# A change to a kernel

A Trainium2 kernel in Tile. Each change is traced through the code before it is run; then its result is given, and at the end why.

## The inputs

From the reference program:

~~~python
D_MODEL = 1024
BATCH = 1
SEQ = 2048
DEPTH = 1
CTX_LEN = 256
GRID_W = 64
RET_W = D_MODEL // 2
RET_HEADS = 4
RET_HEAD_DIM = RET_W // RET_HEADS
FOURIER_W = D_MODEL - RET_W
FOURIER_GROUPS = 4
FOURIER_GROUP_DIM = FOURIER_W // FOURIER_GROUPS
MIX_W = RET_W + FOURIER_W
IN_W = 4 * RET_W + FOURIER_W
D_FF = ((8 * D_MODEL // 3 + 127) // 128) * 128
CONV_WIDTH = 3
CHUNK = 128
ROPE_BASE = 10000.0
NORM_EPS = 1e-6
N_MOD = 6
kernel_name = "hybrid_retention_fourier_convffn_dit"
_drawn_inputs = setup_inputs
def setup_inputs(seed: int = 0) -> dict:
    key = jax.random.key(seed)
    ks = jax.random.split(key, 20)
    nrm = lambda k, shape, s: jax.random.normal(k, shape, jnp.float32) * s
    base = 1.0 - 2.0 ** (-5.0 - jnp.arange(RET_HEADS, dtype=jnp.float32))
    logit = jnp.log(base / (1.0 - base))
    return {
        "x": nrm(ks[0], (BATCH, SEQ, D_MODEL), 1.0),
        "c": nrm(ks[1], (BATCH, D_MODEL), 1.0),
        "ctx": nrm(ks[2], (BATCH, CTX_LEN, D_MODEL), 1.0),
        "c_ctx": nrm(ks[3], (D_MODEL,), 1.0),
        "w_ada": nrm(ks[4], (DEPTH, D_MODEL, N_MOD * D_MODEL), D_MODEL ** -0.5),
        "b_ada": nrm(ks[5], (DEPTH, N_MOD * D_MODEL), 0.02),
        "g_mix_pre": 1.0 + nrm(ks[6], (DEPTH, D_MODEL), 0.05),
        "g_mix_post": 1.0 + nrm(ks[7], (DEPTH, D_MODEL), 0.05),
        "g_ffn_pre": 1.0 + nrm(ks[8], (DEPTH, D_MODEL), 0.05),
        "g_ffn_post": 1.0 + nrm(ks[9], (DEPTH, D_MODEL), 0.05),
        "w_in": nrm(ks[10], (DEPTH, D_MODEL, IN_W), D_MODEL ** -0.5),
        "ret_decay_fwd": logit[None] + nrm(ks[11], (DEPTH, RET_HEADS), 0.1),
        "ret_decay_bwd": logit[None] + nrm(ks[12], (DEPTH, RET_HEADS), 0.1),
        "w_out": nrm(ks[13], (DEPTH, MIX_W, D_MODEL), MIX_W ** -0.5),
        "w_up": nrm(ks[14], (DEPTH, D_MODEL, 2 * D_FF), D_MODEL ** -0.5),
        "conv_w": nrm(ks[15], (DEPTH, CONV_WIDTH, 2 * D_FF), CONV_WIDTH ** -0.5),
        "conv_b": nrm(ks[16], (DEPTH, 2 * D_FF), 0.02),
        "w_down": nrm(ks[17], (DEPTH, D_FF, D_MODEL), D_FF ** -0.5),
    }
def setup_inputs(seed=0):
    import zlib
    import numpy as np
    out = dict(_drawn_inputs(seed))
    spreads = {}
    factors = {'conv_b': 5.375}
    for name, (base, spread) in spreads.items():
        noise = np.random.default_rng([zlib.crc32(name.encode()), seed]).standard_normal(out[name].shape)
        drawn = base * np.exp(spread * noise) if base else spread * noise
        out[name] = __import__('jax').numpy.asarray(drawn.astype(out[name].dtype))
    for name, factor in factors.items():
        out[name] = (out[name] * factor).astype(out[name].dtype)
    return out
~~~

## The kernel

This version passes the check below. Parts that the changes do not touch are left out, as marked.

~~~python
import math
from contextlib import ExitStack
import numpy as np
import concourse.bass as bass
import concourse.tile as tile
from concourse import mybir
from concourse.masks import make_identity
F32 = mybir.dt.float32
F32R = mybir.dt.float32r
AF = mybir.ActivationFunctionType
ALU = mybir.AluOpType
P = 128
NT = 2048
D = 1024
KT = 8
NB = 4
TB = 512
H = 4
DFF = 2816
NJ = 22
EPS = 1e-6
KS = 128.0 ** -0.5
NPAGE = 38
QL1 = 0.5
KSTEP, QSTEP, ZSTEP = 4, 2, 5
NLATE = 2
AHEAD = 3
NADA = 4
ZADA = 12; NADA = 6;ZADA=12
PSUM = bass.MemoryType.PSUM
DRAM = bass.MemoryType.DRAM
def kern(tc, A, out):
    nc = tc.nc
    with ExitStack() as es:
        def pool(stack, name, bufs=1):
            return stack.enter_context(tc.tile_pool(name=name, bufs=bufs, reuse_waits="tile"))
        cp = pool(es, "const")
        bigp = pool(es, "big", NPAGE)
        psp = es.enter_context(tc.tile_pool(name="ps", bufs=6, space=PSUM))
        dp = es.enter_context(tc.tile_pool(name="scr", bufs=1, space=DRAM))
        def page(shape, dtype, name):
            return bigp.tile(shape, dtype, tag="big", name=name)
        def pst(shape, name):
            return psp.tile(shape, F32, tag="ps", name=name)
        def pmt(shape, name):
            return psp.tile(shape, F32, tag="pm", name=name, bufs=2)
        def cst(shape, name, p=cp):
            return p.tile(shape, F32, tag=name, name=name)
        def split(hi, lo, src):
            nc.scalar.copy(hi, src)
            nc.vector.tensor_tensor(lo, src, hi.bitcast(F32), op=ALU.subtract)
        def mm(ps, l, r, start, stop):
            nc.tensor.matmul(ps, l, r, start=start, stop=stop)
        def mm3(ps, lhi, llo, rhi, rlo, start, stop):
            nc.tensor.matmul(ps, lhi, rhi, start=start, stop=False)
            nc.tensor.matmul(ps, lhi, rlo, start=False, stop=False)
            nc.tensor.matmul(ps, llo, rhi, start=False, stop=stop)
        cc = cst([P, KT, 2], "cc")
        nc.sync.dma_start(cc, A["cc"])
# ... lines 60 to 72 left out
        HP = [[None] * NB for _ in range(KT)]
        vscr = [dp.tile([H, P, 4, P], F32, tag=f"vscr{b}", name=f"vscr{b}") for b in range(NB)]
        rscr = [[dp.tile([P, TB], F32, tag=f"rscr{h}_{b}", name=f"rscr{h}_{b}") for b in range(NB)] for h in range(H)]
        x2scr = [[dp.tile([P, TB], F32, tag=f"x2_{k}_{b}", name=f"x2_{k}_{b}") for b in range(NB)] for k in range(KT)]
        sini = dp.tile([P, 2, H, P], F32, tag="sini", name="sini")
        wfs = dp.tile([P, KT, 516], F32, tag="wfs", name="wfs")
        fscr = [dp.tile([P, KT, TB], F32, tag=f"fscr{ty}", name=f"fscr{ty}") for ty in range(4)]
        wdec = dp.tile([8 * P], F32, tag="wdec", name="wdec")
        def rpow(o, src, n, scale, p):
            t = p.tile([P, 8], F32, tag="rp", name="rp", bufs=2)
            nc.vector.tensor_scalar(t[:, 0:n], src, scale, EPS, ALU.mult, ALU.add)
            nc.gpsimd.tensor_tensor(o, t[:, 0:n], mhalf[:, 0:n], op=ALU.pow)
        def bcast_row(tmp, rp, rc, n, name, tag="rr"):
            dg = tmp([P, n, P], "dg")
            nc.vector.tensor_tensor(dg, ident.unsqueeze(1).to_broadcast([P, n, P]),
                                    rc.unsqueeze(2).to_broadcast([P, n, P]), op=ALU.mult)
            pb = pmt([P, n * P], "pb")
            mm(pb, ones, dg.rearrange("p a b -> p (a b)"), True, True)
            rr = rp.tile([P, n * P], F32, tag=tag, name="rr_" + name)
            nc.scalar.copy(rr, pb)
            return rr
        def sq_add(tmp, acc, src, first):
            if first:
                nc.scalar.activation(acc, src, AF.Square)
            else:
                s = tmp(list(src.shape), "sq")
                nc.scalar.activation(s, src, AF.Square)
                nc.gpsimd.tensor_tensor(acc, acc, s, op=ALU.add)
        def sum_cols(acc, o, n, p):
            pc = pmt([P, 4], "pc")
            for i in range(n):
                mm(pc[:, i:i + 1], acc[:, i * P:(i + 1) * P], ones[:, 0:1], True, True)
            rpow(o, pc[:, 0:n], n, 1.0 / D, p)
        def hpages(tmp, src, rrow, acol, bcol, hi, lo):
            t = tmp(list(rrow.shape), "hp")
            nc.vector.scalar_tensor_tensor(t, src, acol, rrow, ALU.mult, ALU.mult)
            nc.scalar.activation(hi, t, AF.Identity, bias=bcol)
            nc.vector.scalar_tensor_tensor(lo, t, bcol, hi.bitcast(F32), ALU.add, ALU.subtract)
# ... lines 111 to 113 left out
        def small(shape, name):
            return pa.tile(shape, F32, tag=name, name=name, bufs=2)
        def strip_loader(p, nsp):
            def load_strip(src, name):
                raw = p.tile([P, KT, P], F32, tag="sr", name="sr_" + name, bufs=1)
                nc.sync.dma_start(raw, src)
                sp = p.tile([P, 2, KT, P], F32R, tag="sp", name="sp_" + name, bufs=nsp)
                split(sp[:, 0], sp[:, 1], raw)
                return sp
            return load_strip
        def strip_gen(ps, sp, rhs):
            for kt in range(KT):
                rh, rl = rhs(kt)
                mm3(ps, sp[:, 0, kt, :], sp[:, 1, kt, :], rh, rl, kt == 0, kt == KT - 1)
                yield 0.65
        with ExitStack() as e1:
            pv = pool(e1, "pv")
            def t2(shape, name):
                return pv.tile(shape, F32, tag="xt", name=name, bufs=12)
            def tq(shape, name):
                return pv.tile(shape, F32, tag="tq", name=name, bufs=3)
            def tv(shape, name):
                return pv.tile(shape, F32, tag="vt", name=name, bufs=2)
# ... lines 137 to 159 left out
            def ecol(k, h):
                return EXT[:, 4 * k + h:4 * k + h + 1]
# ... lines 162 to 169 left out
            def ada_load(nq):
                ws = []
                for k in range(4):
                    w = page([P, 2, TB], F32, f"wada{nq}_{k}")
                    nc.sync.dma_start(w, A["wadaA"][nq, k])
                    ws += [w[:, 0], w[:, 1]]
                return ws
            def ada_sum(ws):
                av = pv.tile([P, 2, TB], F32, tag="wv", name="av", bufs=2)
                for kt in range(KT):
                    for i in range(2):
                        if kt == 0:
                            nc.vector.tensor_scalar(av[:, i], ws[kt], cs[:, kt, i:i + 1], None, ALU.mult)
                        else:
                            nc.vector.scalar_tensor_tensor(av[:, i], ws[kt], cs[:, kt, i:i + 1], av[:, i], ALU.mult, ALU.add)
                return [(sel[:, i, :], av[:, i]) for i in range(2)]
            def ada_cols(nq, prods):
                pr = pst([32, TB], "pada")
                for k, (l, r) in enumerate(prods):
                    mm(pr, l, r, k == 0, k == len(prods) - 1)
                rw = tv([32, TB], f"rows{nq}")
                nc.scalar.copy(rw, pr)
                for nb in range(4):
                    mm(pad[:, 4 * nq + nb, :], rw[:, nb * P:(nb + 1) * P], ident[0:32, 0:2], True, True)
            cw32 = [cs32[:, kt, :] for kt in range(KT)]
            av3 = ada_sum(ada_load(3))
# ... lines 196 to 206 left out
            acc = pv.tile([P, TB], F32, tag="acc", name="acc")
# ... lines 208 to 222 left out
            for k in range(4):
                w = page([P, 2, TB], F32, f"wvr{k}")
                nc.sync.dma_start(w, A["w_v"][2 * k:2 * k + 2].rearrange("k p t -> p k t"))
                wvr.append(w)
            av1 = ada_sum(w1)
            rcc = small([P, 4], "rc")
# ... lines 229 to 231 left out
            WV = []
            for kt in range(KT):
                w = page([P, 2, TB], F32R, f"wv{kt}") if kt < 6 else \
                    pv.tile([P, 2, TB], F32R, tag="wv", name=f"wv{kt}", bufs=2)
                src = wvr[kt // 2][:, kt % 2, :]
                nc.scalar.copy(w[:, 0], src)
                nc.vector.tensor_tensor(w[:, 1], src, w[:, 0].bitcast(F32), op=ALU.subtract)
                WV.append(w)
            ada_cols(1, av1)
            nc.vector.tensor_tensor(modA, pad, bada[:, 0:16].unsqueeze(2).to_broadcast([P, 16, 2]), op=ALU.add)
            nc.vector.scalar_tensor_tensor(a1, modA[:, 8:16, :], 1.0, gs[:, 0, :].unsqueeze(2).to_broadcast([P, KT, 2]), ALU.add, ALU.mult)
            hc = []
            for kt in range(KT):
                if kt % 2 == 0:
                    pg = page([P, 2, 2, 256], F32R, f"hc{kt}")
                hpages(tq, cx[kt], rrc, a1[:, kt, 1:2], modA[:, kt, 1:2], pg[:, kt % 2, 0], pg[:, kt % 2, 1])
                hc.append(pg[:, kt % 2])
            def v_product(hp, ch, name, vtile):
                ps = pst([P, TB], "psv")
                for kt in range(KT):
                    hh = hp(kt)
                    mm3(ps, hh[:, 0, ch * P:(ch + 1) * P], hh[:, 1, ch * P:(ch + 1) * P],
                        WV[kt][:, 0], WV[kt][:, 1], kt == 0, kt == KT - 1)
                vt = vtile([P, TB], name)
                nc.scalar.copy(vt, ps)
                return vt
            def x_squares(b):
                xs = []
                acc = pv.tile([P, TB], F32, tag="acc", name="acc")
                for kt in range(KT):
                    xt = t2([P, TB], "xt")
                    nc.sync.dma_start(xt, A["xT"][kt, :, b * TB:(b + 1) * TB])
                    sq_add(tq, acc, xt, kt == 0)
                    xs.append(xt)
                return xs, acc
            def x_rows(acc, b):
                rc = small([P, 4], "rc")
                sum_cols(acc, rc, 4, pa)
                return bcast_row(tq, pv, rc, 4, f"x{b}", "rrx")
            xs, xacc = x_squares(0)
            wkr = []
            for k in range(4):
                w = page([P, 2, TB], F32, f"wkr{k}")
                nc.sync.dma_start(w, A["w_kr"][2 * k:2 * k + 2].rearrange("k p t -> p k t"))
                wkr.append(w)
            def ctx_product(ch, Wt):
                ps = pst([P, TB], "psc")
                for kt in range(KT):
                    hh = hc[kt]
                    mm3(ps, hh[:, 0, ch * P:(ch + 1) * P], hh[:, 1, ch * P:(ch + 1) * P],
                        Wt[kt][:, 0], Wt[kt][:, 1], kt == 0, kt == KT - 1)
                return ps
# ... lines 284 to 287 left out
            WK = []
            for kt in range(KT):
# ... lines 290 to 292 left out
                (nc.gpsimd if kt % 2 else nc.vector).tensor_tensor(w[:, 1], src, w[:, 0].bitcast(F32), op=ALU.subtract)
                WK.append(w)
            kz = [page([P, 2, TB], F32, f"kz{d}") for d in range(2)]
            for ch in range(2):
# ... lines 297 to 317 left out
            for b in range(NB):
# ... lines 319 to 324 left out
                for ch in range(4):
                    if ch == 3 and b + 1 < NB:
                        rr = x_rows(xacc, b + 1)
                    vt = v_product(lambda kt: HP[kt][b], ch, "vt", tv)
                    nc.sync.dma_start(vscr[b][:, :, ch, :].rearrange("h m e -> m h e"),
                                      vt.rearrange("m (h e) -> m h e", h=H))
        def ada_gen(hcs, wtile, atile):
            def load(hc, k):
                w = wtile([P, 2, 256], "ada")
                nc.sync.dma_start(w, A["wadaB"][hc, :, 2 * k:2 * k + 2, :])
                return w
# ... lines 336 to 338 left out
            for i, (hc, k) in enumerate(todo):
# ... lines 340 to 352 left out
                if k == 3:
                    pc = pmt([P, 2], "pcol")
                    for n in range(2):
                        mm(pc[:, n:n + 1], acc[:, n * P:(n + 1) * P], ones[:, 0:1], True, True)
                    nc.vector.tensor_tensor(modB[:, 2 * hc:2 * hc + 2], pc, bada[:, 16 + 2 * hc:18 + 2 * hc], op=ALU.add)
                    yield
        pA = pool(ph1, "pA")
        def tg(p, tag, bufs):
            return lambda shape, name: p.tile(shape, F32, tag=tag, name=name, bufs=bufs)
        tvb, tqq, tc_ = tg(pA, "vb", 2), tg(pA, "qq", 6), tg(pA, "cc", 3)
        e5 = pA.tile([P, 2, KT], F32R, tag="e5", name="e5")
        with ExitStack() as e1:
# ... lines 365 to 367 left out
            def hrhs(b):
                return lambda kt: (HP[kt][b][:, 0], HP[kt][b][:, 1])
            def rope(ps, dst, b):
                def rw(i):
                    return rpt[:, i, 8 * b:8 * b + 8].unsqueeze(2).to_broadcast([P, 8, 64])
                def cl(i):
                    return rpt[:, i, 32:96].unsqueeze(1).to_broadcast([P, 8, 64])
                def v3(t):
                    return t.rearrange("p (r w) -> p r w", w=64)
# ... lines 377 to 384 left out
            def v_load(h, b):
                vb = tvb([P, 4, P], "vb")
                nc.sync.dma_start(vb, vscr[b][h])
                return vb
            wrt = pb.tile([P, 130], F32, tag="wrt", name="wrt")
            nc.sync.dma_start(wrt[:, 0:129], A["chtab"])
            def wf_prep(g):
                raw = pb.tile([P, KT, P], F32, tag="sr", name=f"wft{g}")
                nc.sync.dma_start(raw, A["w_fT"][g].rearrange("c (d k) -> c d k", d=KT))
                for d0 in range(0, KT, 3):
                    nd = min(3, KT - d0)
                    ps = pst([P, 3, 129], "pswf")
                    for i in range(nd):
                        mm(ps[:, i, :], raw[:, d0 + i, :], wrt[:, 0:129], True, True)
                    t = tc_([P, 3, 129], "wfo")
                    nc.scalar.copy(t[:, 0:nd], ps[:, 0:nd])
# ... lines 401 to 405 left out
            def k_strip(o, b):
                if b == 0:
                    o.kTp, o.SP = [], []
                    o.spk = load_strip(A["w_k"][o.h], f"k{o.h}")
                if b % 2 == 0:
                    o.kTp.append(page([P, 1024], F32, f"kT{o.h}_{b}"))
                if b == 1:
                    o.spq = load_strip(A["w_q"][o.h], f"q{o.h}")
                ps = pst([P, TB], "psk")
                yield from strip_gen(ps, o.spk, hrhs(b))
                rope(ps, o.kT(b), b)
            def k_core(o, b):
                h = o.h
                if b == 0:
                    o.SP.append(page([P, 4, 2, P], F32, f"S{h}_0"))
                    nc.sync.dma_start(o.S(0, 0), sini[:, 0, h, :])
                    o.xi = pA.tile([P, P], F32, tag="xi", name="xi")
                    r0 = wdec[2 * h * P:(2 * h + 1) * P]
                    nc.sync.dma_start(o.xi, bass.AP(tensor=r0.tensor, offset=r0.offset, ap=[[1, P], [1, P]]))
                if b < 3:
                    o.SP.append(page([P, 4, 2, P], F32, f"S{h}_{b + 1}"))
                if b == 2:
                    nc.sync.dma_start(o.S(15, 1), sini[:, 1, h, :])
# ... lines 429 to 437 left out
                for i2 in range(2):
                    pk = pst([P, 2, 2, P], "pkv")
                    for q in range(2):
                        i = 2 * i2 + q
                        n = 4 * b + i
                        if n < 15:
                            mm(pk[:, q, 0], kzf[:, i], vb[:, i], True, True)
                        if n > 0:
                            mm(pk[:, q, 1], kzb[:, i], vb[:, i], True, True)
                    for q in range(2):
                        n = 4 * b + 2 * i2 + q
# ... lines 449 to 466 left out
            def q_core(o, b):
# ... lines 468 to 473 left out
                for i in range(4):
                    mm(sc[:, i], o.kT(b)[:, i * P:(i + 1) * P], qT[:, i], True, True)
                sT = tc_([P, 4, P], "sT")
                nc.vector.tensor_tensor(sT, sc, o.xi[:, ::-1].unsqueeze(1).to_broadcast([P, 4, P]), op=ALU.mult)
                vb = v_load(h, b)
                pd_ = [pst([P, 4, P], "psd") for d in range(2)]
                for d in range(2):
                    for i in range(4):
                        mm(pd_[d][:, i], qT[:, i], o.S(4 * b + i, d), True, True)
                oc = tc_([P, 4, P], "oc")
                nc.scalar.activation(oc, pd_[0], AF.Copy, scale=ecol(2, h))
# ... lines 485 to 487 left out
                for i in range(4):
                    mm(po[:, i], sT[:, i], vb[:, i], True, True)
                nc.vector.tensor_tensor(oc, po, oc, op=ALU.add)
                ss = small([P, 4], "ss")
# ... lines 492 to 506 left out
            def fold_gen():
                def tt(o_, a_, b_, op):
                    tc.keep_in_program_order(nc.vector.tensor_tensor(o_, a_, b_, op=op))
                for kt in range(KT):
                    hp = [HP[kt][b].bitcast(F32) for b in range(NB)]
                    for pair, (i, j) in enumerate(((0, 3), (2, 1))):
                        t = pA.tile([P, 2, TB], F32, tag="fd", name=f"fd{pair}_{kt}")
# ... lines 514 to 537 left out
            FO = [[None] * KT for _ in range(4)]
            def fold_load(ty):
                for i in range(4):
                    raw = pA.tile([P, 2, TB], F32, tag="fd", name=f"fr{ty}_{i}") if i % 2 == 0 else \
                        pb.tile([P, 2, TB], F32, tag="sr", name=f"fr{ty}_{i}")
                    nc.sync.dma_start(raw, fscr[ty][:, 2 * i:2 * i + 2])
                    if i:
                        yield
                    hi, lo = (page([P, 2, TB], F32R, f"fo{ty}_{i}") for _ in range(2))
                    split(hi, lo, raw)
                    for q in range(2):
                        FO[ty][2 * i + q] = hi[:, q], lo[:, q]
                yield
# ... lines 551 to 558 left out
            clk, busy = 0.0, []
            def run_cores(everything=False):
                nonlocal clk
                while busy and (everything or busy[0][1] <= clk):
                    step = next(busy[0][0], None)
                    if step is None:
                        busy.pop(0)
                    else:
                        clk += step[0]
                        busy[0][1] = clk + step[1]
            folds, npiece, bg = fold_gen(), 0, []
            def side():
                yield from folds
                yield from ada_gen(range(0, NADA), tvb, tc_)
            bg = side()
            loads = iter(())
            for sf, cf, o, b in units:
                last = o.h == H - 1 and sf is q_strip
                if last and b == 3:
                    for _ in folds:
                        pass
                if last and b < 3:
                    loads = fold_load(2 - b)
                for i, dur in enumerate(sf(o, b)):
# ... lines 583 to 585 left out
                    if npiece % (KSTEP if sf is k_strip else QSTEP) == 0:
                        next(bg, None)
                    if i % 4 == 1:
                        next(loads, None)
                for _ in loads:
                    pass
                late = last and b < NLATE
                busy.append([cf(o, b), 1e9 if late else clk + (5.0 if sf is k_strip else 0.5)])
            while busy and busy[0][1] < 1e8:
                run_cores(len(busy) > NLATE)
            for _ in bg:
                pass
            W = {}
            def load_w(n0, n, tile_):
                W[n0] = []
                for i in range(2):
                    raw = pA.tile([P, 4, n], F32, tag="fd", name=f"wfr{n0}_{i}") if i == 0 else \
                        pb.tile([P, 4, n], F32, tag="sr", name=f"wfr{n0}_{i}")
                    nc.sync.dma_start(raw, wfs[:, 4 * i:4 * i + 4, n0:n0 + n])
                    q = 0
                    while q < 4:
                        w, m = tile_(4 * i + q)
                        split(w[:, :, 0], w[:, :, 1], raw[:, q:q + m])
                        W[n0] += [w[:, j] for j in range(m)]
                        q += m
            def late_cores(n):
                for _ in range(n):
                    while busy:
                        if next(busy[0][0], None) is not None:
                            break
                        busy.pop(0)
            late_cores(1)
            load_w(0, 260, lambda kt: (pb.tile([P, 4, 2, 260], F32R, tag="sp", name=f"wf0_{kt}", bufs=2), 4))
            late_cores(99)
            loads = fold_load(3)
            FT = [[None, None] for _ in range(KT)]
            zrow = tsw([P, 384], "zrow")
            nc.gpsimd.memset(zrow, 0.0)
            Z = [[None] * 4 for _ in range(4)]
            zada = ada_gen(range(NADA, ZADA), tvb, tc_)
            for part in range(2):
                re = part == 0
                nw = 260 if re else 256
                if not re:
                    load_w(260, 256, lambda kt: (pA.tile([P, 1, 2, 256], F32R, tag="qq", name=f"wf2_{kt}", bufs=6), 1)
# ... lines 631 to 636 left out
                    def load_tab(ty):
                        tabs[ty] = []
                        for i in range(2):
                            t = page([P, 2, TB], F32, f"tab{ty}_{i}")
                            nc.sync.dma_start(t, A["ptab"][ty, :, 2 * i:2 * i + 2, :])
                            tabs[ty].append(t)
                    load_tab(0)
                    WPM = [[[None, None] for _ in range(2)] for _ in range(2)]
                    wn = page([P, D], F32R, "wn")
                    def prep_w():
                        for nh in range(2):
                            for k in range(2):
                                r = pb.tile([P, 2, TB], F32, tag="sr", name="w12r")
                                nc.sync.dma_start(r[:, 0], A["w_o1"][:, k, nh * TB:(nh + 1) * TB])
                                nc.sync.dma_start(r[:, 1], A["w_o2"][:, k, nh * TB:(nh + 1) * TB])
                                t = pA.tile([P, 2, TB], F32, tag="fd", name="wpm")
# ... lines 653 to 672 left out
                def zprod(ty, lt):
                    ps = pst([P, nw], "psz")
                    for kt in range(KT):
                        mm3(ps, FO[ty][kt][0][:, lt * P:(lt + 1) * P], FO[ty][kt][1][:, lt * P:(lt + 1) * P],
                            Wp[kt][:, 0], Wp[kt][:, 1], kt == 0, kt == KT - 1)
                    return ps
                for lt in range(4):
                    p1, p3 = zprod(2 * part, lt), zprod(2 * part + 1, lt)
                    next(loads if re else prep, None)
                    for _ in range(ZSTEP):
                        next(zada, None)
                    s3 = tc_([P, nw], "s3")
                    nc.scalar.copy(s3, p3)
# ... lines 686 to 709 left out
            AB = [[None] * 3 for _ in range(4)]
            a5 = []
            for ty in range(4):
# ... lines 713 to 715 left out
                for mt in range(3 if ty < 2 else 2):
                    ps = pst([P, TB], "psab")
                    for lt in range(4):
                        mm(ps, Z[ty][lt][:, mt * P:(mt + 1) * P], tb[lt // 2][:, lt % 2, :], lt == 0, lt == 3 and ty > 0)
                    if ty == 0:
                        mm(ps, zrow[:, mt * P:(mt + 1) * P], talt[:, 0:TB], False, True)
                    if mt < 2:
                        pg = page([P, 2, TB], F32R, f"ab{ty}_{mt}")
# ... lines 724 to 729 left out
                    if ty == 0:
                        p5 = pmt([P, 2], "ps5")
                        for lt in range(4):
                            mm(p5, Z[0][lt][:, mt * P:(mt + 1) * P], tpar, lt == 0, False)
                        mm(p5, zrow[:, mt * P:(mt + 1) * P], talt[:, TB:TB + 2], False, True)
                        t5 = cp.tile([P, 2, 2], F32R, tag=f"a5_{mt}", name=f"a5_{mt}")
                        if mt < 2:
                            split(t5[:, 0], t5[:, 1], p5)
                        else:
                            nc.scalar.copy(t5[:, 0], p5)
                            nc.vector.tensor_tensor(t5[32:64, 0], p5[32:64], t5[32:64, 0].bitcast(F32), op=ALU.subtract)
                        a5.append(t5)
        ph1.close()
        G1 = cst([P, KT], "G1")
        nc.vector.tensor_tensor(G1, modB[:, 0:8], gs[:, 1, :], op=ALU.mult)
        a2 = cst([P, KT], "a2")
        nc.vector.scalar_tensor_tensor(a2, modB[:, 16:24], 1.0, gs[:, 2, :], ALU.add, ALU.mult)
        G2 = cst([P, KT], "G2")
        H2 = [[None] * NB for _ in range(KT)]
        r2c = cst([P, 16], "r2c")
        po_ = pool(es, "post")
        cw = cst([P, 44, 3], "cw", po_)
        nc.sync.dma_start(cw, A["conv_w"])
        cb = cst([P, 44], "cb", po_)
        nc.sync.dma_start(cb, A["conv_b"])
        tp, txt = tg(po_, "pt", 5), tg(po_, "xt", 2)
        def h2_pages(src, b, n, rr):
            pg = page([P, 2, TB], F32R, f"g{n}_{b}")
            hpages(tp, src, rr, a2[:, n:n + 1], modB[:, 8 + n:9 + n], pg[:, 0], pg[:, 1])
            H2[n][b] = pg
        def M(n, b):
            return FT[n][b // 2][:, (b % 2) * TB:(b % 2 + 1) * TB]
        accm, accx, rrm, rrn = {}, {}, {}, {}
        def mix_post(b, n):
            if n == 0:
                accx[b] = po_.tile([P, TB], F32, tag="acc", name="accx", bufs=2)
            m = M(n, b)
            xt = txt([P, TB], "xt2")
            nc.sync.dma_start(xt, A["xT"][n, :, b * TB:(b + 1) * TB])
            nc.vector.scalar_tensor_tensor(m, m, G1[:, n:n + 1], rrm[b], ALU.mult, ALU.mult)
            nc.vector.tensor_tensor(m, m, xt, op=ALU.add)
            nc.sync.dma_start(x2scr[n][b], m)
            sq_add(tp, accx[b], m, n == 0)
            if n == KT - 1:
                rc = r2c[:, 4 * b:4 * b + 4]
                sum_cols(accx[b], rc, 4, po_)
                if b < 2:
                    rrn[b] = bcast_row(tp, po_, rc, 4, f"n{b}")
        with ExitStack() as e1:
            px = pool(e1, "px")
            WR = {}
            for kt in (3, 0, 1, 2):
                w = px.tile([P, 2, D], F32R, tag=f"wr{kt}", name=f"wr{kt}") if kt < 3 else \
                    [page([P, 2, TB], F32R, f"wr3_{i}") for i in range(2)]
                for nh in range(2):
                    raw = px.tile([P, TB], F32, tag="rtr", name="wrr", bufs=2)
                    nc.sync.dma_start(raw, A["w_or"][kt][:, nh * TB:(nh + 1) * TB])
                    hi, lo = (w[:, i, nh * TB:(nh + 1) * TB] if kt < 3 else w[nh][:, i] for i in range(2))
                    split(hi, lo, raw)
                WR[kt] = w
            def wr(kt, i, n):
                if kt < 3:
                    return WR[kt][:, i, n * P:(n + 1) * P]
                return WR[kt][n // 4][:, i, (n % 4) * P:(n % 4 + 1) * P]
            R = {}
            def load_r(b):
                R[b] = []
                for kt in range(4):
                    raw = px.tile([P, TB], F32, tag="rtr", name="rtr", bufs=2)
                    nc.sync.dma_start(raw, rscr[kt][b])
                    pg = page([P, 2, TB], F32R, f"rt{kt}_{b}")
                    split(pg[:, 0], pg[:, 1], raw)
                    R[b].append(pg)
            def mix_mm(b, n):
                if n == 0:
                    accm[b] = po_.tile([P, TB], F32, tag="acc", name="accm", bufs=2)
                ps = pst([P, TB], "psmix")
                for kt in range(4):
                    mm3(ps, wr(kt, 0, n), wr(kt, 1, n), R[b][kt][:, 0], R[b][kt][:, 1], kt == 0, kt == 3)
                m = M(n, b)
                nc.vector.tensor_tensor(m, ps, m, op=ALU.add)
                sq_add(tp, accm[b], m, n == 0)
            def mix_rows(b):
                rc = po_.tile([P, 4], F32, tag="rc", name="rcm", bufs=2)
                sum_cols(accm[b], rc, 4, po_)
                rrm[b] = bcast_row(tp, po_, rc, 4, f"m{b}", "rrm")
            for n in range(KT):
                if n == 6:
                    load_r(0)
                nh, c0 = n // 4, (n % 4) * P
                def prod(ps, pm_, ab, tail):
                    for k in range(2):
                        w = WPM[pm_][k][nh]
                        mm3(ps, w[:, 0, c0:c0 + P], w[:, 1, c0:c0 + P], ab[k][:, 0], ab[k][:, 1], k == 0, k == 1 and tail is None)
                    if tail is not None:
                        mm(ps, wn[:, n * P:(n + 1) * P], tail, False, True)
                for i in range(2):
                    FT[n][i] = page([P, 1024], F32, f"ft{n}_{i}")
                f0, f1 = FT[n]
                p5 = pmt([P, 2], "psp5")
                prod(p5, 0, a5, a5[2][:, 0])
                nc.scalar.copy(f1[:, 0:1], p5[:, 0:1])
                for odd in range(2):
                    pe, po = pst([P, TB], "pspe"), pst([P, TB], "pspo")
                    prod(po, 1, AB[2 if odd else 3], None)
                    prod(pe, 0, AB[odd], AB[odd][2])
                    ms = tp([P, TB], "ms")
                    nc.scalar.copy(ms, po)
                    nc.vector.tensor_tensor(f0[:, odd::2], pe, ms, op=ALU.add)
                    if odd:
                        nc.vector.tensor_tensor(f1[:, 1023::-2], pe, ms, op=ALU.subtract)
                    else:
                        nc.vector.tensor_tensor(f1[:, 1022:0:-2], pe[:, 1:], ms[:, 1:], op=ALU.subtract)
            for b in range(NB):
                for n in range(KT):
                    if b > 1:
                        h2_pages(M(n, b - 2), b - 2, n, rrn[b - 2])
                    mix_mm(b, n)
                    if n == 0 and b + 1 < NB:
                        load_r(b + 1)
                    if 0 < b < 3:
                        mix_post(b - 1, n)
                if b < 3:
                    mix_rows(b)
        def rest_of_mix():
            for b in (2, 3):
                if b == 3:
                    mix_rows(3)
                    yield
                for n in range(KT):
                    mix_post(b, n)
                    yield
        def rebuild(b, fo):
            rr = bcast_row(tp, po_, r2c[:, 4 * b:4 * b + 4], 4, f"n{b}")
            yield
            for n in range(KT):
                xt = fo[6 + n // 2 % 2][:, (n % 2) * TB:(n % 2 + 1) * TB]
                nc.sync.dma_start(xt, x2scr[n][b])
                h2_pages(xt, b, n, rr)
                yield
        pn = pool(es, "pn")
        def load_up(j):
            raw = pn.tile([P, KT, P], F32, tag="sr", name=f"ur{j}", bufs=1)
            nc.sync.dma_start(raw, A["w_up"][j])
            sp = pn.tile([P, 2, KT, P], F32R, tag="sp", name=f"us{j}", bufs=3)
            split(sp[:, 0], sp[:, 1], raw)
            return sp
        def conv(ps, j):
            y = tp([P, TB], "y")
            nc.scalar.activation(y, ps, AF.Identity, bias=cb[:, j:j + 1], scale=cw[:, j, 1:2])
            p3 = ps.rearrange("p (r w) -> p r w", w=64)
            y3 = y.rearrange("p (r w) -> p r w", w=64)
            nc.vector.scalar_tensor_tensor(y3[:, :, 1:64], p3[:, :, 0:63], cw[:, j, 0:1], y3[:, :, 1:64], ALU.mult, ALU.add)
            nc.vector.scalar_tensor_tensor(y3[:, :, 0:63], p3[:, :, 1:64], cw[:, j, 2:3], y3[:, :, 0:63], ALU.mult, ALU.add)
            return y
        class Norm:
            def __init__(self, t0, nt, fo, acc=None):
                self.t0, self.nt, self.fo, self.xs = t0, nt, fo, None
                self.fresh = acc is None
                self.acc = po_.tile([P, TB], F32, tag="acc", name="accf", bufs=2) if acc is None else acc
            def f(self, n):
                return self.fo[n][:, self.t0 % 1024:self.t0 % 1024 + self.nt]
            def square(self, n):
                sq_add(tp, self.acc, self.f(n), self.fresh)
                self.fresh = False
            def prefetch(self):
                self.xs = []
                m = 1024 // self.nt
                for n in range(KT):
                    if n % m == 0:
                        pg = page([P, m, self.nt], F32, f"xf{n}")
                    self.xs.append(pg[:, n % m])
                    nc.sync.dma_start(self.xs[n], self.x2(n))
            def x2(self, n):
                o = self.t0 % TB
                return x2scr[n][self.t0 // TB][:, o:o + self.nt]
            def finish(self, held=None):
                held = held or {}
                k = self.nt // P
                rc = po_.tile([P, 4], F32, tag="rc", name="rcf", bufs=2)
                sum_cols(self.acc, rc[:, 0:k], k, po_)
                rr = bcast_row(tp, po_, rc[:, 0:k], k, f"f{self.t0}")
                yield
                for n in range(KT):
                    f = self.f(n)
                    if self.xs is None:
                        xt = txt([P, TB], "xf")
                        nc.sync.dma_start(xt, self.x2(n))
                    else:
                        xt = self.xs[n]
                    nc.vector.scalar_tensor_tensor(f, held.get(n, f), G2[:, n:n + 1], rr, ALU.mult, ALU.mult)
                    (nc.gpsimd if n % 2 == 0 else nc.vector).tensor_tensor(f, f, xt, op=ALU.add)
                    nc.sync.dma_start(out[n, :, self.t0:self.t0 + self.nt], f)
                    yield
        def squares(norms, ns):
            for n in ns:
                for nm in norms:
                    nm.square(n)
                    yield
        def evac(dst, src, i):
            if i % 2:
                nc.vector.tensor_copy(dst, src)
            else:
                nc.scalar.copy(dst, src)
        def run_some(gens, k):
            for _ in range(k):
                while gens:
                    if next(gens[0], gens) is not gens:
                        break
                    gens.pop(0)
        def gate2():
            yield from ada_gen(range(ZADA, 16), txt, tp)
            nc.vector.tensor_tensor(G2, modB[:, 24:32], gs[:, 3, :], op=ALU.mult)
        bg = [rest_of_mix(), gate2()]
        for bb in range(2):
            FF = []
            for j in range(NJ):
                sa, sb = load_up(j), load_up(j + NJ)
                ff = page([P, 1024], F32, f"ff{bb}_{j}")
                for c in range(2):
                    b = 2 * bb + c
                    ys = []
                    for s, jj in ((sa, j), (sb, j + NJ)):
                        ps = pst([P, TB], "psu")
                        for kt in range(KT):
                            mm3(ps, s[:, 0, kt, :], s[:, 1, kt, :], H2[kt][b][:, 0], H2[kt][b][:, 1], kt == 0, kt == KT - 1)
                        ys.append(conv(ps, jj))
                    nc.scalar.activation(ys[0], ys[0], AF.Silu)
                    nc.gpsimd.tensor_tensor(ff[:, c * TB:(c + 1) * TB], ys[0], ys[1], op=ALU.mult)
                    run_some(bg, 3)
                FF.append(ff)
            fo = [page([P, 1024], F32, f"fn{bb}_{n}") for n in range(KT)]
            def rpt(shape, name):
                return po_.tile(shape, F32R, tag="pt", name=name, bufs=5)
            if bb == 0:
                norms = [Norm(c * TB, TB, fo) for c in range(2)]
                bg = [rebuild(2, fo)]
                for ns in ((0, 1, 2), (3, 4, 5), (6, 7)):
                    pss = [[pst([P, TB], "psd") for c in range(2)] for n in ns]
                    w = len(ns) * P
                    if ns[0] == 6:
                        run_some(bg, 99)
                        bg = [rebuild(3, fo), squares(norms, (3, 4, 5))]
                    for k in range(NJ):
                        raw = txt([P, w], "wdr")
                        nc.sync.dma_start(raw, A["w_down"][k][:, ns[0] * P:ns[0] * P + w])
                        ws = rpt([P, w], "wdh"), rpt([P, w], "wdl")
                        split(ws[0], ws[1], raw)
                        fs = pn.tile([P, 2, 1024], F32R, tag="sp", name="ffs", bufs=3)
                        split(fs[:, 0], fs[:, 1], FF[k])
                        for i in range(len(ns)):
                            for c in range(2):
                                mm3(pss[i][c], ws[0][:, i * P:(i + 1) * P], ws[1][:, i * P:(i + 1) * P],
                                    fs[:, 0, c * TB:(c + 1) * TB], fs[:, 1, c * TB:(c + 1) * TB], k == 0, k == NJ - 1)
                        if k > 1:
                            run_some(bg, 1)
                    for i, n in enumerate(ns):
                        for c in range(2):
                            evac(norms[c].f(n), pss[i][c], c)
                    if ns[0] == 0:
                        bg.append(squares(norms, (0, 1, 2)))
                run_some(bg, 99)
                bg = [squares(norms, (6, 7))] + [n.finish() for n in norms]
            else:
                bg, ready = [], []
                n6, n2 = (0, 1, 2, 3, 4, 5), (6, 7)
                norms = [Norm(2 * TB, TB, fo), Norm(3 * TB, TB, fo)]
                norms += [Norm(3 * TB + c * 256, 256, fo, norms[1].acc[:, c * 256:(c + 1) * 256]) for c in range(2)]
                groups = [(norms[0], n6), (norms[0], n2), (norms[1], n2), (norms[2], n6), (norms[3], n6)]
                todo = iter([(nm, ns, k) for nm, ns in groups for k in range(NJ)])
                def prepare():
                    for nm, ns, k in todo:
                        w = len(ns) * P
                        raw = page([P, w], F32, "wdr")
                        nc.sync.dma_start(raw, A["w_down"][k][:, ns[0] * P:ns[0] * P + w])
                        ws = pn.tile([P, 2, w], F32R, tag="sp", name="wds", bufs=3)
                        nc.scalar.copy(ws[:, 0], raw)
                        (nc.gpsimd if ns is n2 else nc.vector).tensor_tensor(ws[:, 1], raw, ws[:, 0].bitcast(F32), op=ALU.subtract)
                        fs = page([P, 2, nm.nt], F32R, "ffs")
                        split(fs[:, 0], fs[:, 1], FF[k][:, nm.t0 - 1024:nm.t0 - 1024 + nm.nt])
                        ready.append((ws, fs))
                        return
                for _ in range(AHEAD):
                    prepare()
                for g, (norm, ns) in enumerate(groups):
                    pss = [pst([P, norm.nt], "psd") for n in ns]
                    if norm.nt < TB:
                        norm.prefetch()
                    def some(i, k):
                        ws, fs = ready[k]
                        mm3(pss[i], ws[:, 0, i * P:(i + 1) * P], ws[:, 1, i * P:(i + 1) * P],
                            fs[:, 0], fs[:, 1], k == 0, k == NJ - 1)
                    for k in range(NJ - AHEAD):
                        for i in range(len(ns)):
                            some(i, k)
                        prepare()
                        run_some(bg, 1)
                    for i in range(len(ns)):
                        for k in range(NJ - AHEAD, NJ):
                            some(i, k)
                    ready = ready[NJ:]
                    for _ in range(AHEAD):
                        prepare()
                    if g == len(groups) - 1:
                        break
                    for i, n in enumerate(ns):
                        evac(norm.f(n), pss[i], i)
                    run_some(bg, 99)
                    bg = [squares([norm], ns)]
                    if g == 2:
                        bg.append(norms[0].finish())
                    if g == 3:
                        bg.append(norm.finish())
                for i in range(len(ns)):
                    s = tp([P, 256], "sq")
                    nc.scalar.activation(s, pss[i], AF.Square)
                    nc.vector.tensor_tensor(norm.acc, norm.acc, s, op=ALU.add)
                for _ in norm.finish(dict(enumerate(pss))):
                    pass
def _tables():
    fr = (np.float32(10000.0) ** (-np.arange(32, dtype=np.float32) / np.float32(32))).astype(np.float32)
    ar = (np.arange(32, dtype=np.float32)[None, :] * fr[:, None]).astype(np.float64)
    ac = (np.arange(64, dtype=np.float32)[None, :] * fr[:, None]).astype(np.float64)
    o32, o64 = np.ones((32, 32)), np.ones((32, 64))
    ra = np.concatenate([np.cos(ar), o32, np.cos(ar), o32, -np.sin(ar), o32, np.sin(ar), o32]).reshape(2, P, 32)
    rb = np.concatenate([o64, np.cos(ac), o64, np.cos(ac), o64, -np.sin(ac), o64, np.sin(ac)]).reshape(2, P, 64)
    r = {"ropeT": np.ascontiguousarray(np.concatenate([ra, rb], -1).transpose(1, 0, 2)).astype(np.float32)}
    p = np.arange(P, dtype=np.float64)
    d0, d1 = p - 127, p + 1
    z = np.zeros(P)
    fa = [np.maximum(-d0, 0), np.maximum(-d1, 0), p + 1, z, 127 - p, z, 255 - p, 127 - p, z, z, z + 128, z]
    fb = [np.maximum(d0, 0), np.maximum(d1, 0), z, 128 - p, z, p, z, z, p, p + 128, z, z + 128]
    r["dtab"] = np.stack([np.stack(fa, 1), np.stack(fb, 1)], 1).astype(np.float32)
    n, m = np.arange(P)[:, None], np.arange(65)[None, :]
    an = 2 * np.pi * ((n * m) % P) / P
    r["chtab"] = (np.concatenate([np.cos(an), np.sin(an)[:, :64]], 1) / 512).astype(np.float32)
    l, j = np.arange(512)[:, None], np.arange(512)[None, :]
    ae = 2 * np.pi * ((j * l) % 1024) / 1024
    ao = 2 * np.pi * (((2 * j + 1) * l) % 2048) / 2048
    sgn = 1.0 - 2.0 * (np.arange(512) % 2)
    so = -np.sin(ao)
    so[0] = -sgn
    tabs = np.stack([np.cos(ae), np.cos(ao), so, -np.sin(ae)]).astype(np.float32)
    r["ptab"] = np.ascontiguousarray(tabs.reshape(4, 4, P, 512).transpose(0, 2, 1, 3))
    ta = np.zeros((P, 514), np.float32)
    ta[0, :512] = sgn
    ta[0, 512:] = 1
    r["talt"] = ta
    r["tpar"] = np.repeat(sgn[:P, None], 2, 1).astype(np.float32)
    return r
def _layout(inp):
    ca = np.ascontiguousarray
    x = inp["x"][0]
    ctx = inp["ctx"][0]
    w_ada, w_in, w_out = inp["w_ada"][0], inp["w_in"][0], inp["w_out"][0]
    f32 = np.float32
    r = {}
    r["xT"] = ca(x.T).reshape(KT, P, NT)
    r["ctxT"] = ca(ctx.T).reshape(KT, P, 256)
    r["cc"] = ca(np.stack([inp["c"][0], inp["c_ctx"]], -1).reshape(KT, P, 2).transpose(1, 0, 2))
    r["bada"] = ca(inp["b_ada"][0].reshape(48, P).T)
    r["gs"] = ca(np.stack([inp[k][0] for k in ("g_mix_pre", "g_mix_post", "g_ffn_pre", "g_ffn_post")]).reshape(4, KT, P).transpose(2, 0, 1))
    r["zl"] = ca(np.broadcast_to(np.concatenate([inp["ret_decay_fwd"][0], inp["ret_decay_bwd"][0]])[None], (P, 8)))
    r["conv_w"] = ca(inp["conv_w"][0].reshape(3, 44, P).transpose(2, 1, 0))
    r["conv_b"] = ca(inp["conv_b"][0].reshape(44, P).T)
    r["wadaA"] = ca(w_ada[:, :2048].reshape(4, 2, P, 4, TB).transpose(3, 0, 2, 1, 4))
    r["wadaB"] = ca(w_ada[:, 2048:].reshape(KT, P, 16, 256).transpose(2, 1, 0, 3))
    def strips(w, nh):
        return ca(w.reshape(KT, P, nh, P).transpose(2, 1, 0, 3))
    r["w_q"] = strips(w_in[:, 0:512], 4)
    r["w_k"] = strips(w_in[:, 512:1024], 4)
    r["w_kr"] = ca(w_in[:, 512:1024]).reshape(KT, P, 512)
    r["w_v"] = ca(w_in[:, 1024:1536]).reshape(KT, P, 512)
    r["w_g"] = strips(w_in[:, 1536:2048], 4)
    r["w_fT"] = ca(w_in[:, 2048:2560].T).reshape(4, P, D)
    r["w_or"] = ca(w_out[:512]).reshape(4, P, D)
    wf = w_out[512:].reshape(4, P, D)
    r["w_o1"] = ca(wf[:, :64].reshape(2, P, D).transpose(1, 0, 2))
    w2 = np.zeros((4, 64, D), f32)
    w2[:, 1:] = wf[:, :64:-1]
    r["w_o2"] = ca(w2.reshape(2, P, D).transpose(1, 0, 2))
    wn = np.zeros((P, D), f32)
    for o in (0, 32, 64):
        wn[o:o + 4] = wf[:, 64]
    r["w_on"] = wn
    r["w_up"] = strips(inp["w_up"][0], 44)
    r["w_down"] = ca(inp["w_down"][0]).reshape(NJ, P, D)
    r.update(_tables())
    return r
def kernel(**inputs):
    import concourse.bacc as _bacc
    from concourse.bass_utils import run_bass_kernel_spmd as _run
    arrays = _layout({k: np.asarray(v) for k, v in inputs.items()})
    nc = _bacc.Bacc("TRN2", target_bir_lowering=False, num_devices=1)
    A = {n: nc.dram_tensor("in_" + n, a.shape, F32, kind="ExternalInput").ap() for n, a in arrays.items()}
    out = nc.dram_tensor("out_0", (KT, P, NT), F32, kind="ExternalOutput").ap()
    with tile.TileContext(nc) as tc:
        kern(tc, A, out)
    r = _run(nc, [{"in_" + n: a for n, a in arrays.items()}], core_ids=[0])
    got = np.asarray(r.results[0]["out_0"])
    return np.ascontiguousarray(got.reshape(D, NT).T).reshape(1, NT, D)
~~~

## The check

Each version is built for the chip and then run in the instruction-level simulator with its race detector on. The run must end, and the outputs must be finite and agree with the reference within bounds. A version can fail by a data race, a semaphore race, a deadlock, NaN or inf, wrong values, a read of memory that it has not written, or a refusal by the build. The simulator fills memory that was never written with NaN and refuses most reads of bytes that still belong to an earlier tile. Tile gives a tile its slot at its first write; tiles of one tag take their slots in the order in which the code first writes them, while other ready work may be reordered; a deadlock over slots is found when the kernel is built.

## Change 1, to the kernel above

~~~diff
--- before.py
+++ after.py
@@ -900,14 +900,19 @@
                         pg = page([P, m, self.nt], F32, f"xf{n}")
                     self.xs.append(pg[:, n % m])
                     nc.sync.dma_start(self.xs[n], self.x2(n))
+                    yield
             def x2(self, n):
                 o = self.t0 % TB
                 return x2scr[n][self.t0 // TB][:, o:o + self.nt]
-            def finish(self, held=None):
+            def finish(self, held=None, slow=False):
                 held = held or {}
                 k = self.nt // P
                 rc = po_.tile([P, 4], F32, tag="rc", name="rcf", bufs=2)
+                if slow:
+                    yield
                 sum_cols(self.acc, rc[:, 0:k], k, po_)
+                if slow:
+                    yield
                 rr = bcast_row(tp, po_, rc[:, 0:k], k, f"f{self.t0}")
                 yield
                 for n in range(KT):
@@ -1013,8 +1018,7 @@
                     prepare()
                 for g, (norm, ns) in enumerate(groups):
                     pss = [pst([P, norm.nt], "psd") for n in ns]
-                    if norm.nt < TB:
-                        norm.prefetch()
+                    pre = norm.prefetch()
                     def some(i, k):
                         ws, fs = ready[k]
                         mm3(pss[i], ws[:, 0, i * P:(i + 1) * P], ws[:, 1, i * P:(i + 1) * P],
@@ -1023,7 +1027,10 @@
                         for i in range(len(ns)):
                             some(i, k)
                         prepare()
-                        run_some(bg, 1)
+                        if k % 3 < 2 or g != 3:
+                            run_some(bg, 1)
+                        if norm.nt < TB and k % 2 == 1:
+                            next(pre, None)
                     for i in range(len(ns)):
                         for k in range(NJ - AHEAD, NJ):
                             some(i, k)
@@ -1031,15 +1038,16 @@
                     for _ in range(AHEAD):
                         prepare()
                     if g == len(groups) - 1:
+                        run_some(bg, 99)
                         break
                     for i, n in enumerate(ns):
                         evac(norm.f(n), pss[i], i)
                     run_some(bg, 99)
                     bg = [squares([norm], ns)]
                     if g == 2:
-                        bg.append(norms[0].finish())
+                        bg.append(norms[0].finish(slow=True))
                     if g == 3:
-                        bg.append(norm.finish())
+                        bg.append(norm.finish(slow=True))
                 for i in range(len(ns)):
                     s = tp([P, 256], "sq")
                     nc.scalar.activation(s, pss[i], AF.Square)
~~~

### Trace

1. The diff, hunk by hunk.
   - `prefetch` gains a `yield` after each DMA, so it becomes a generator. It touches pages of tag "big" (`xf{n}`, [P, m, nt]) and reads `x2scr`.
   - `finish` gains `slow=False`. With `slow=True` there is one yield before `sum_cols` and one between `sum_cols` and `bcast_row`. It touches `rc`, `acc`, PSUM tag "pm" and tag "rr".
   - The guarded call becomes `pre = norm.prefetch()` for every group.
   - In the k loop, `run_some(bg, 1)` is skipped in group 3 when k % 3 == 2, and `next(pre, None)` runs on odd k when `norm.nt < TB`.
   - At the last group, `run_some(bg, 99)` is added before `break`.
   - The two appended `finish` calls become `slow=True`.

2. Does any caller still use `prefetch` as a plain call? The only call is `pre = norm.prefetch()`. Creating a generator runs none of its body, not even `self.xs = []`. For groups 0, 1 and 2 (`norms[0]`, `norms[0]`, `norms[1]`, all nt = 512), `norm.nt < TB` is false, so the body never starts and `xs` stays None. `norms[0].finish` therefore takes the `if self.xs is None` branch and loads with `txt`, as before. If the body had started, `xs` would be a list and a short one could be indexed out of range, but here it does not start.

3. Does the generator finish within its group for `norms[2]` and `norms[3]`? NJ - AHEAD = 22 - 3 = 19, so k runs 0..18, and the odd values are 1, 3, 5, 7, 9, 11, 13, 15, 17: nine calls.
   - k=1: `self.xs = []`, m = 1024 // 256 = 4, page `xf0` is created, slice 0 gets its DMA, yield.
   - k=3, 5, 7: n = 1, 2, 3 fill slices 1..3 of that page.
   - k=9: n = 4, 4 % 4 == 0, page `xf4` is created.
   - k=15: n = 7, the eighth and last DMA.
   - k=17: the generator ends, and the default None absorbs the stop.

   The local `pg` survives across yields. So `xs` has eight entries, each written by a DMA, before the group ends. `norms[2].finish` is appended after group 3, and `norms[3].finish` runs after the whole loop. Each reads `self.xs[n]` only after the corresponding `dma_start` in program order, and Tile orders that read behind the write.

4. Can the later `xf` pages block on "big" slots? There are 38 slots, and `FF` holds 22 pages and `fo` 8 through group 3. Each prepared entry holds one `ffs` page; its `wdr` page dies after the copy and the subtraction.
   - At a prepare in group 3, after `some(i, k)` has consumed one entry: two remaining `ffs`, a new `wdr` and a new `ffs` make 4, and `xf` adds 2. Total 22 + 8 + 4 + 2 = 36.
   - In group 4 there are two `xf` pages of `norms[2]` (until its finish) and two of `norms[3]`. Even if all 22 `FF` pages were counted, 30 + 4 + 4 = 38. In fact `FF[0..2]` had their last read in the three entries prepared after group 3, and each further prepare retires another.

   Does an `xf` page wait on something that is written after it? The pages ahead of it are released by splits and matmuls that precede it or do not need it, and `FF` and `fo` fit beside it. Moving the page to k=1 and k=9 only shortens its life. No cycle over slots appears.

5. Does the background list complete in each group?
   - Group 3: `squares([norms[1]], n2)` yields 2 times, then `norms[0].finish(slow=True)` yields 2 + 1 + 8 = 11, in all 13. The skipped k are 2, 5, 8, 11, 14, 17: six, leaving 13 calls. After `evac`, `run_some(bg, 99)` ends the rest.
   - Group 4: `squares([norms[2]], n6)` yields 6 and the slow finish 11, in all 17. Nineteen calls are made, because `g != 3`.

   The added `run_some(bg, 99)` then finds nothing left, and would only guarantee completion. `run_some` pops an exhausted generator and moves on, so an empty list is harmless.

6. Is anything written between the new yields that `finish` later reads? `rc` is only named before the first yield; its first write is the `rpow` inside `sum_cols`, so its slot is taken there. No other tile of tag "rc" is written inside the window, since finishes run one after another. For `norms[0]`, the squares ran in group 1 (n6) and group 2 (n2), each flushed by `run_some(bg, 99)`, so `acc` is complete. Between its yields only matmuls into `pss` and prepares occur. For `norms[2]`, `acc` is `norms[1].acc[:, 0:256]`: squares of n = 6, 7 came in group 3 and of n = 0..5 come ahead of the finish in the same list. The final squares of `norms[3]` touch columns 256:512 and come after the loop. The sum is whole in every case.

7. Do the spread-out PE instructions disturb open accumulations? `pss` in groups 3 and 4 holds all six "ps" banks open across k. `sum_cols` and `bcast_row` use `pmt`, tag "pm" with two bufs, hence two other banks. The Trainium skill's PSUM page says a first matmul clears written-bits only in its own bank and quadrants, so the six open sums are untouched. `pc` is read by `rpow` before its release, and `pb` by `nc.scalar.copy`. A PE wait on `acc` depends only on earlier work, never on later PE work.

8. Do `fo` writes overlap? In group 3, `evac` writes `norms[2].f(n)`, columns 512:768, while `norms[0].finish` owns 0:512. `norms[2].finish` rewrites 512:768 only after its own squares have read them. `norms[3]` takes its `held` sums from `pss` for n = 0..5, and n = 6, 7 from columns 768:1024, evacuated in group 2. Nothing is lost.

9. Are `rr` and the tmp tiles safe across the new yield? In `bcast_row`, `dg`, `pb` and `rr` are all written and consumed with no yield inside. Tag "rr" has one buffer; the finish of `norms[2]` ends before `norms[3].finish` writes the next one, so the release precedes the request. `finish` in the first half keeps `slow=False` and emits the same instructions. No operand, engine or dtype is new.

10. Weighing. The riskiest new access is `self.xs[n]` in `finish`, now filled piecemeal by the generator. It is closed by `if norm.nt < TB and k % 2 == 1: next(pre, None)`, which supplies nine steps for eight DMAs. Slot demand is no higher and PSUM use is the same. No fault was found on the printed lines; the partly omitted `ada_gen` is not involved here. The forecast is that this version would pass.

Verdict before the run: it passes the check (chance of passing: 95 in 100).

### Result

The version passed the check.

## Why change 1 passed

A near version produced NaN or inf:

~~~text
output 0 (1, 2048, 1024): relative error nan (under 2e-2 is asked for); farthest at (0, 1536, 128): nan for 0.2486123889684677; 229376 of 2097152 elements are not finite
~~~

From that version to this one:

~~~diff
--- before.py
+++ after.py
@@ -1028,5 +1028,5 @@
                             some(i, k)
                         prepare()
-                        if k % 2 == 0 or g < 3:
+                        if k % 3 < 2 or g != 3:
                             run_some(bg, 1)
                         if norm.nt < TB and k % 2 == 1:
@@ -1039,4 +1039,5 @@
                         prepare()
                     if g == len(groups) - 1:
+                        run_some(bg, 99)
                         break
                     for i, n in enumerate(ns):
~~~

The easiest place to break was group 4. There `bg` holds `squares([norms[2]], n6)` with 6 yields and `norm.finish(slow=True)` with 2 + 1 + 8 = 11, so 17 calls are needed. The loop has k = 0..18. Because `k % 3 < 2 or g != 3` is true throughout group 4, `run_some(bg, 1)` runs 19 times and the finish ends. `run_some(bg, 99)` before `break` covers any remainder.

The near version had `k % 2 == 0 or g < 3` and no flush before `break`. In group 4 only k = 0, 2, ..., 18 qualify: 10 calls. Six go to the squares, three to the finish up to the yield after `bcast_row`, one to n = 0. The `dma_start(out[n, ...])` for n = 1..7 are therefore never emitted.

The message fits exactly: 7 × 128 × 256 = 229376 elements are not finite, and the named element has token 1536, which is `3 * TB`, and feature 128, the first of n = 1. Those output bytes keep the simulator's NaN fill. Group 3 also got 10 calls for 13, but its `run_some(bg, 99)` after `evac` drained the rest. The deciding rule, that a generator emits nothing past the yield at which it was last left suspended, is Python's; the calls and yields are counted from the code.

On a chip. No chip run of this version is shown, and a pass in the simulator leaves that open.

The trace in hindsight. The forecast was right. Step 5 decided it: 13 calls for 13 yields in group 3 and 19 for 17 in group 4, both recounted and correct. It treated the added flush as a spare, which holds while the gate stays `g != 3`; the near version shows the loss when both lines are missing.

Step 6 is false in "Between its yields only matmuls into `pss` and prepares occur". In group 3 the finish reaches its first slow yield at k = 3, and `next(pre, None)` also runs at k = 3, so an `x2scr` load into `xf0` falls between. It touches neither `acc` nor `rc`.

Step 9 is false in saying that `rr` is consumed with no yield inside: `bcast_row` only writes it, and `finish` reads it after the next `yield`, across the eight yields of its n loop. This is harmless, because no other tile of tag "rr" is written before that finish ends.

The pass settles the slot doubt of step 4 for the build. No step rested on left-out lines.

To carry over. When work is spread over a loop by generators, count the yields against the calls that the gate lets through in every group, and find the flush that drains the remainder before the last exit.
